# A change to a kernel

A Trainium2 kernel in Tile for eight cores. Each change is traced through the code before it is run; then its result is given, and at the end why.

## The inputs

From the reference program:

~~~python
D_MODEL = 1024
BATCH = 1
SEQ = 1024
DEPTH = 1
HEAD_DIM = 64
A_Q_HEADS = 8
A_KV_HEADS = 2
B_HEADS = 8
D_MIX = (A_Q_HEADS + B_HEADS) * HEAD_DIM
A_Q_W = A_Q_HEADS * HEAD_DIM
A_KV_W = A_KV_HEADS * HEAD_DIM
B_W = B_HEADS * HEAD_DIM
D_IN = A_Q_W + 2 * A_KV_W + 3 * B_W
WINDOW = 128
BLOCK = 128
ROT_DIMS = HEAD_DIM // 4
ROPE_THETA = 500000.0
GRID_W = 64
NA_ROWS_MAX = 8
NA_COLS = 16
N_EXPERTS = 32
TOP_K = 4
D_FF = 1024
SWIGLU_LIMIT = 7.0
SWIGLU_ALPHA = 1.702
MOE_BLOCK = 128
EPS = 1e-5
NEG = -1e30
kernel_name = "hybrid_swa_natten_moe_adaln"
_first_inputs = setup_float32
_narrow_inputs = setup_float32
_drawn_inputs = setup_float32
def setup_float32(seed: int = 0) -> dict:
    key = jax.random.key(0)
    ks = jax.random.split(key, 20)
    f32 = jnp.float32
    nrm = lambda k, shape, sc: jax.random.normal(k, shape, f32) * sc
    return {
        "x": nrm(ks[0], (BATCH, SEQ, D_MODEL), 1.0),
        "c": nrm(ks[1], (BATCH, D_MODEL), 1.0),
        "w_ada": nrm(ks[2], (DEPTH, D_MODEL, 6 * D_MODEL), D_MODEL ** -0.5),
        "b_ada": nrm(ks[3], (DEPTH, 6 * D_MODEL), 0.02),
        "w_in": nrm(ks[4], (DEPTH, D_MODEL, D_IN), D_MODEL ** -0.5),
        "sink": nrm(ks[5], (DEPTH, A_Q_HEADS), 1.0),
        "rpb": nrm(ks[6], (DEPTH, B_HEADS, 2 * NA_ROWS_MAX - 1, 2 * NA_COLS - 1), 0.5),
        "g_out_a": 1.0 + nrm(ks[7], (DEPTH, A_Q_W), 0.02),
        "g_out_b": 1.0 + nrm(ks[8], (DEPTH, B_W), 0.02),
        "w_out": nrm(ks[9], (DEPTH, D_MIX, D_MODEL), D_MIX ** -0.5),
        "w_router": nrm(ks[10], (DEPTH, D_MODEL, N_EXPERTS), D_MODEL ** -0.5),
        "b_router": nrm(ks[11], (DEPTH, N_EXPERTS), 0.01),
        "w_gate_up": nrm(ks[12], (DEPTH, N_EXPERTS, D_MODEL, 2 * D_FF), D_MODEL ** -0.5),
        "b_gate_up": nrm(ks[13], (DEPTH, N_EXPERTS, 2 * D_FF), 0.01),
        "w_down": nrm(ks[14], (DEPTH, N_EXPERTS, D_FF, D_MODEL), D_FF ** -0.5),
        "b_down": nrm(ks[15], (DEPTH, N_EXPERTS, D_MODEL), 0.01),
        "g_final": 1.0 + nrm(ks[16], (D_MODEL,), 0.02),
    }
def setup_float32(seed=0):
    import zlib
    import numpy as np
    out = dict(_first_inputs(seed))
    spreads = {}
    factors = {}
    for name, (base, spread) in spreads.items():
        noise = np.random.default_rng([zlib.crc32(name.encode()), seed]).standard_normal(out[name].shape)
        drawn = base * np.exp(spread * noise) if base else spread * noise
        out[name] = __import__('jax').numpy.asarray(drawn.astype(out[name].dtype))
    for name, factor in factors.items():
        out[name] = (out[name] * factor).astype(out[name].dtype)
    return out
def setup_float32(seed=0):
    out = dict(_narrow_inputs(seed))
    wider = {'sink': 6.69,
     'g_out_a': 3.14,
     'g_out_b': 3.15,
     'b_gate_up': 12.0,
     'b_down': 12.0,
     'g_final': 3.26}
    for name, times in wider.items():
        mean = out[name].mean()
        out[name] = (mean + times * (out[name] - mean)).astype(out[name].dtype)
    return out
def setup_float32(seed=0):
    import zlib
    import numpy as np
    out = dict(_drawn_inputs(seed))
    spreads = {}
    factors = {}
    for name, (base, spread) in spreads.items():
        noise = np.random.default_rng([zlib.crc32(name.encode()), seed]).standard_normal(out[name].shape)
        drawn = base * np.exp(spread * noise) if base else spread * noise
        out[name] = __import__('jax').numpy.asarray(drawn.astype(out[name].dtype))
    for name, factor in factors.items():
        out[name] = (out[name] * factor).astype(out[name].dtype)
    return out
def setup_inputs():
    return {k: jnp.asarray(v).astype(jnp.bfloat16) for k, v in setup_float32(0).items()}
~~~

## The kernel

This version passes the check below. Parts that the changes do not touch are left out, as marked.

~~~python
import numpy as np
import ml_dtypes
import concourse.bass as bass
import concourse.tile as tile
from concourse import mybir
from concourse.kernels.custom_comms.mesh import tile_mesh_allgather_device, tile_mesh_alltoall_device
BF = mybir.dt.bfloat16
F32 = mybir.dt.float32
ALU = mybir.AluOpType
ACTF = mybir.ActivationFunctionType
AX = mybir.AxisListType
RG = [list(range(8))]
NEG = -1e30
P = 128
# ... lines 15 to 20 left out
FP16 = mybir.dt.float16
I32 = mybir.dt.int32
U32 = mybir.dt.uint32
ET = mybir.EngineType
def consts_np():
# ... lines 26 to 28 left out
    cs, sn = np.cos(ang).astype(np.float32), np.sin(ang).astype(np.float32)
# ... lines 30 to 32 left out
    maskA = np.zeros((128, 384), np.float32)
    maskA[:, 0:128] = np.where(k >= q, 0, NEG)
    maskA[:, 256:384] = np.where(k <= q, 0, NEG)
    qq = np.arange(64)
    cst = np.clip(qq - 8, 0, 48)
    D = np.zeros((32, 64, 64), np.float32)
    for kk in range(64):
        for qv in range(64):
            if cst[qv] <= kk < cst[qv] + 16:
                D[kk - qv + 15, kk, qv] = 1.0
# ... lines 43 to 54 stand in the diff
    iota64 = np.tile(np.arange(64, dtype=np.float32), (128, 1))
    rpack = np.concatenate([tokid, trash, iota16, iota64], axis=1)
    R = np.zeros((32, 2, 8, 128), np.float32)
# ... lines 58 to 60 left out
    return (np.ascontiguousarray(f32pack), np.ascontiguousarray(bfpack),
            np.ascontiguousarray(D.reshape(32, 4096).astype(ml_dtypes.bfloat16)),
            np.ascontiguousarray(rpack), np.ascontiguousarray(rpack.astype(np.float16)), np.ascontiguousarray(R.reshape(32, 2048).astype(np.float16)))
# ... lines 64 to 69 left out
def colrow(nc, s, out, col, n):
    for h in range(0, n, 4):
# ... lines 72 to 74 left out
        nc.scalar.copy(out=out[:, h * P:(h + 4) * P], in_=gp[:].rearrange("p a b -> p (a b)"))
def phase_attention(tc, ins, s):
    nc = tc.nc
    cp, wp, ps, big = s.cp, s.wa, s.ps, s.big
    pid = s.pid
    ld, ld2 = nc.sync, nc.scalar
    f32p, bfp, Dt, rpk, rpk16, Rk = consts_np()
    wada = big.tile([P, 8, 6, P], BF, name="wada")
    hT = big.tile([P, 8, 1024], BF, name="hT")
    wqkv = big.tile([P, 8, 384], BF, name="wqkv")
# ... lines 85 to 93 stand in the diff
    Dm = big.tile([P, 4096], BF, name="Dm")
    c8 = cp.tile([8, P], BF, name="c8")
    ld2.dma_start(out=c8[:], in_=ins["c"][0, :].rearrange("(a p) -> a p", p=P))
    cf_t = nc.inline_tensor(f32p, name="cf_tab")
# ... lines 98 to 105 stand in the diff
    nc.scalar.activation(out=ct[:], in_=c8[:], func=ACTF.Exp, scale=-1.0)
    chain = []
    def paced(d, lag):
        if len(chain) >= lag:
            tc.add_manual_dep(d.ins, chain[-lag].ins.name, mybir.DependencyInfo(mybir.DependencyClass.Sync, mybir.DependencyReason.DATA), reason="pace")
        chain.append(d)
    wa_v = ins["w_ada"][0].rearrange("(k p) (s c) -> p k s c", p=P, s=6)
    def load_ada(sec):
        paced(ld.dma_start(out=wada[:, :, sec, :], in_=wa_v[:, :, sec, bass.ds(pid * P, P)]), 3)
# ... lines 115 to 118 left out
    for j in range(8):
        if j % 2 == 0:
            xt = big.tile([P, 2, 1024], BF, name=f"xt{j // 2}", tag=f"xt{j // 2}")
        paced(ld.dma_start(out=xt[:, j % 2, :], in_=ins["x"][0, j * P:(j + 1) * P, :]), 3)
        xts.append(xt[:, j % 2, :])
    win = ins["w_in"]
    kvh = pid // 4
    offs = [pid * 64, pid * 64 + 768, kvh * 64 + 512, pid * 64 + 1280, kvh * 64 + 640, pid * 64 + 1792]
    for g, o_ in enumerate(offs):
# ... lines 128 to 139 stand in the diff
    ld.dma_start(out=gouts[0:4, :], in_=ins["g_out_a"][0, :].rearrange("(a p) -> a p", p=P))
    ld.dma_start(out=gouts[4:8, :], in_=ins["g_out_b"][0, :].rearrange("(a p) -> a p", p=P))
    for sec in range(2, 6):
# ... lines 143 to 164 stand in the diff
    nc.vector.reciprocal(ct2[:], ct1[:])
    ca = wp.tile([8, P], F32, name="ca")
    nc.vector.tensor_mul(ca[:], ct2[:], c8[:])
    cps = ps.tile([P, 8], F32, name="cps", tag="mm")
    nc.tensor.transpose(cps[:], ca[:], identf[0:8, 0:8])
# ... lines 170 to 172 left out
    mod = cp.tile([P, 48], F32, name="mod")
# ... lines 174 to 187 left out
    def mod_use(h):
        s0, s1 = secs[h]
        sl = slice(8 * s0, 8 * s1)
# ... lines 191 to 197 left out
    for j in range(8):
        xt = xts[j]
        tp = ps.tile([P, 8, P], BF, name="tp", tag="tp")
# ... lines 201 to 212 left out
    s.mod, s.sc1 = mod, sc1
# ... lines 214 to 228 left out
    nc.scalar.copy(out=rowb[:], in_=rbp[:])
    gmb = big.tile([P, 1024], F32, name="gmb", tag="xt0")
    scb = big.tile([P, 1024], F32, name="scb", tag="xt1")
    shb = big.tile([P, 1024], F32, name="shb", tag="xt2")
    gT = cp.tile([P, 8], F32, name="gT")
    wr = Dm[:, 3072:3584].bitcast(F32).rearrange("p (k c) -> p k c", k=8)
    wrf = Dm[:, 3584:4096].bitcast(F32).rearrange("p (k c) -> p k c", k=8)
    br = cp.tile([P, 32], F32, name="br")
    def mod_rows():
        mod_use(1)
        nc.vector.tensor_scalar(out=mod[:, 32:40], in0=mod[:, 32:40], scalar1=1.0, scalar2=None, op0=ALU.add)
        mtp = ps.tile([32, P], F32, name="mtp", tag="tp")
        nc.tensor.transpose(mtp[:], mod[:, 16:48], identf)
        mts = big.tile([32, P], F32, name="mts")
# ... lines 243 to 256 stand in the diff
        for half in range(2):
            tb = ps.tile([P, 32, 16], F32, name="tb", tag="mm")
            for kk in range(32):
                for h in range(2):
                    nc.tensor.matmul(tb[64 * h:64 * h + 64, kk, 0:15], lhsT=Dv[:, half * 32 + kk, :], rhs=rpbT[:, :], start=True, stop=True)
            dst0 = T2b[0:64, :].rearrange("p (o k) -> p k o", k=64)
            nc.vector.tensor_scalar(out=dst0[:, half * 32:half * 32 + 32, :], in0=tb[0:64, :, 0:15], scalar1=8.0, scalar2=None, op0=ALU.mult)
# ... lines 264 to 271 stand in the diff
            nc.tensor.matmul(pj[:], lhsT=hT[:, k, j * P:(j + 1) * P], rhs=wq2[:, k, :], start=(k == 0), stop=(k == 7))
        nc.vector.scalar_tensor_tensor(out=qkv[:, j, :], in0=pj[:], scalar=rs[:, j:j + 1], in1=rowb[:], op0=ALU.mult, op1=ALU.add)
        xr = qkv[:, j, 0:256].rearrange("p (g c) -> p g c", g=2)
        t1 = wp.tile([P, 2, 16], F32, name="t1", tag="t1")
        t2 = wp.tile([P, 2, 16], F32, name="t2", tag="t2")
        nc.vector.tensor_mul(t1[:], xr[:, :, 0:16], rope[:, j:j + 1, 0:16].to_broadcast([P, 2, 16]))
        nc.vector.tensor_mul(t2[:, :, 0:8], xr[:, :, 8:16], rope[:, j:j + 1, 16:24].to_broadcast([P, 2, 8]))
        nc.vector.tensor_mul(t2[:, :, 8:16], xr[:, :, 0:8], rope[:, j:j + 1, 24:32].to_broadcast([P, 2, 8]))
        nc.vector.tensor_add(xr[:, :, 0:16], t1[:], t2[:])
    def qk_t(j):
        tq = ps.tile([P, 2, P], BF, name="tq", tag="tp")
# ... lines 283 to 302 stand in the diff
            Sb = SbA[actr[0] % 3]
# ... lines 304 to 357 stand in the diff
             ((A, 6), 7), ((A, 7), 7), ((B, 5), 7), ((B, 6), 7), ((B, 7), 7)]
    q_s, q_x, q_o = [u for u in units], [], []
    tail_x = [True]
    left = [8, 8]
    done_t = -1
    def unit_step():
        nonlocal q_s, q_x, q_o
        if q_s and q_s[0][1] <= done_t:
# ... lines 366 to 381 left out
    for step in range(40):
        if step < 8:
            proj(step)
            if step == 1:
                bias_tables()
            if step == 3:
                mod_part(1)
# ... lines 389 to 412 stand in the diff
    ta = big.tile([P, 1024], F32, name="ta")
    x2 = cp.tile([P, 1024], F32, name="x2")
    s2 = cp.tile([P, 2], F32, name="s2")
    xT = Dm[:, 0:2048].bitcast(F32).rearrange("p (k c) -> p k c", k=8)
    z = big.tile([P, 1024], F32, name="z", tag="xt3")
    for br_ in range(2):
        tp = ps.tile([P, 4, P], BF, name="tp", tag="tp")
        for g in range(4):
            nc.tensor.transpose(tp[:, g, :], orx[br_][:, 2 * g:2 * g + 2, :].rearrange("p r c -> p (r c)"), ident)
# ... lines 422 to 425 left out
    for br_ in range(2):
        for n in range(2):
            sl = slice(n * 512, (n + 1) * 512)
# ... lines 429 to 441 left out
    for n in range(2):
# ... lines 443 to 445 left out
        if n == 0:
            nc.scalar.copy(out=xT[:, 0:4, :], in_=xp[:])
        else:
            nc.vector.tensor_copy(out=xT[:, 4:8, :], in_=xp[:])
    s.x2 = x2
    nc.vector.tensor_mul(z[:, 512:1024], x2[:, 512:1024], scb[:, 512:1024])
    s2s = cp.tile([P, 1], F32, name="s2s")
    nc.gpsimd.tensor_add(s2s[:], s2[:, 0:1], s2[:, 1:2])
    r2 = cp.tile([P, 1], F32, name="r2")
    rsq(nc, wp, s, r2[:], s2s[:], 1.0 / 1024, 1e-5, 1)
# ... lines 456 to 462 stand in the diff
        nc.vector.scalar_tensor_tensor(out=h2[:, sl], in0=z[:, sl], scalar=r2[:], in1=shb[:, sl], op0=ALU.mult, op1=ALU.add)
    h2_half(0)
    L = cp.tile([P, 32], F32, name="L")
    nc.vector.scalar_tensor_tensor(out=L[:], in0=lg[:], scalar=r2[:], in1=br[:], op0=ALU.mult, op1=ALU.add)
# ... lines 467 to 469 left out
    nc.vector.tensor_scalar(out=nv[:], in0=v8[:, 0:1], scalar1=-1.0, scalar2=None, op0=ALU.mult)
# ... lines 471 to 475 left out
    nc.vector.scalar_tensor_tensor(out=gm[:], in0=L[:], scalar=v8[:, 3:4], in1=eL[:], op0=ALU.is_ge, op1=ALU.mult, accum_out=gs[:])
    gr = cp.tile([P, 1], F32, name="gr")
    nc.vector.reciprocal(gr[:], gs[:])
    G = cp.tile([P, 32], F32, name="G")
    nc.vector.tensor_scalar(out=G[:], in0=gm[:], scalar1=gr[:], scalar2=None, op0=ALU.mult)
    tile_mesh_allgather_device(tc, s.Ga[:], G[:], "R p e -> S p R e", replica_groups=RG)
# ... lines 482 to 500 stand in the diff
    Gl = rp.tile([P, 8, 8], F32, name="Gl")
    nc.vector.tensor_copy(out=Gl[:], in_=s.Ga[:, :, bass.ds((s.pid_dve // 2) * 8, 8)])
    Mb = rp.tile([P, 8, 8], BF, name="Mb")
    nc.vector.tensor_scalar(out=Mb[:], in0=Gl[:], scalar1=0.0, scalar2=None, op0=ALU.is_gt)
    pp = ps.tile([P, 8, 8], F32, name="posp", tag="mm")
    nc.tensor.matmul(pp[:], lhsT=s.U, rhs=Mb[:], start=True, stop=False)
    for j in range(7):
        nc.tensor.matmul(pp[:, j + 1:8, :], lhsT=s.ones[:], rhs=Mb[:, j:j + 1, :].to_broadcast([P, 7 - j, 8]), start=False, stop=(j == 6))
    cps = ps.tile([P, 8], F32, name="cntp", tag="mm")
# ... lines 510 to 529 left out
    def counts():
        cnt = rp.tile([P, 8], F32, name="cnt")
        nc.vector.tensor_copy(out=cnt[:], in_=cps[:])
        cnti = cp.tile([1, 32], I32, name="cnti")
        nc.vector.tensor_copy(out=cnti[:, 0:8], in_=cnt[0:1, :])
        nc.vector.tensor_scalar(out=cnti[:, 8:16], in0=cnt[0:1, :], scalar1=1.0, scalar2=512.0, op0=ALU.max, op1=ALU.min)
        c5 = rp.tile([1, 8], F32, name="c5")
        nc.vector.tensor_scalar(out=c5[:], in0=cnt[0:1, :], scalar1=-512.0, scalar2=1.0, op0=ALU.add, op1=ALU.max)
        nc.vector.tensor_scalar(out=cnti[:, 18:26], in0=c5[:], scalar1=512.0, scalar2=None, op0=ALU.min)
        nc.vector.tensor_reduce(out=cnti[:, 16:17], in_=cnt[0:1, 0:3], axis=AX.X, op=ALU.max)
        nc.vector.tensor_reduce(out=cnti[:, 17:18], in_=cnt[0:1, 3:8], axis=AX.X, op=ALU.max)
        ivd = rp.tile([P, 8, 8], F32, name="ivd")
        nc.vector.tensor_tensor(out=ivd[:], in0=s.rpk[:, 0:8].unsqueeze(1).to_broadcast([P, 8, 8]), in1=cnt[:].unsqueeze(2).to_broadcast([P, 8, 8]), op=ALU.is_ge)
        s.cnti, s.ivd = cnti, ivd
    s.counts = counts
def route_part(tc, s, e0, e1, hi=0, mid=None):
    nc = tc.nc
    ps, rp = s.ps, s.rp
    ne = e1 - e0
    es = slice(e0, e1)
    sh16, sh32 = [P, 8, ne, 16], [P, 8, ne, 32]
    tok16, iota16, iota64 = s.rpk16[:, 0:8], s.rpk16[:, 9:25], s.rpk16[:, 25:89]
    if hi == 0:
        nc.vector.tensor_tensor(out=s.Bo[:, :, es, :], in0=iota16.unsqueeze(1).unsqueeze(1).to_broadcast(sh16), in1=s.lof[:, :, es].unsqueeze(3).to_broadcast(sh16), op=ALU.is_equal)
        nc.vector.tensor_tensor(out=s.BB[:, :, es, 16:32], in0=s.Bo[:, :, es, :], in1=s.Gl[:, :, es].unsqueeze(3).to_broadcast(sh16), op=ALU.mult)
    nc.vector.tensor_tensor(out=s.A[:, :, es, :], in0=iota64[:, 32 * hi:32 * hi + 32].unsqueeze(1).unsqueeze(1).to_broadcast(sh32), in1=s.hif[:, :, es].unsqueeze(3).to_broadcast(sh32), op=ALU.is_equal)
    if hi == 0:
        nc.vector.tensor_tensor(out=s.BB[:, :, es, 0:16], in0=s.Bo[:, :, es, :], in1=tok16.unsqueeze(2).unsqueeze(2).to_broadcast(sh16), op=ALU.mult)
    Lp = ps.tile([32, ne, 32], F32, name="Lp", tag="mm")
    for e in range(e0, e1):
        for j in range(8):
            nc.tensor.matmul(Lp[:, e - e0, :], lhsT=s.BB[:, j, e, :], rhs=s.A[:, j, e, :], start=(j == 0), stop=(j == 7))
    if mid:
        mid()
    Ls = rp.tile([32, ne * 4, 8], FP16, name=f"Ls{e0}{hi}")
    nc.vector.tensor_copy(out=Ls[:].rearrange("p a b -> p (a b)"), in_=Lp[:].rearrange("p a b -> p (a b)"))
    idp = ps.tile([P, 2, ne * 4], F32, name="idp", tag="mm")
    Rv = s.Rk[:].rearrange("k (g r q) -> k g r q", g=2, r=8)
    for g in range(2):
        for r in range(8):
            nc.tensor.matmul(idp[:, g, :], lhsT=Rv[:, g, r, :], rhs=Ls[:, :, r], start=(r == 0), stop=(r == 7))
    cs_ = slice(4 * hi, 4 * hi + 4)
    nc.vector.scalar_tensor_tensor(out=s.idx[:, es, cs_], in0=s.ivd[:, es, cs_], scalar=s.rpk[:, 8:9], in1=idp[:, 0, :].rearrange("p (a b) -> p a b", b=4), op0=ALU.mult, op1=ALU.add)
    nc.vector.tensor_scalar(out=s.gsl[:, es, cs_], in0=idp[:, 1, :].rearrange("p (a b) -> p a b", b=4), scalar1=1.0 / 1.702, scalar2=None, op0=ALU.mult)
def phase_moe(tc, ins, s):
    nc = tc.nc
    cp, ps, mp = s.cp, s.ps, s.mp
    bgT = s.bgT
    xgb = s.xgb
    xgT, hid = s.xgT, s.hid
# ... lines 580 to 582 left out
    cs, ns, mxs = [], [], []
    def vals():
        why = "counts of 0/1 masks over 1024 tokens, clamped where they size an access"
        for out, lo, hi, mn, mx in ((cs, 0, 8, 0, 1024), (ns, 8, 16, 1, 512), (mxs, 16, 18, 0, 1024)):
            _, v = nc.values_load_multi_w_load_instructions(s.cnti[0:1, lo:hi], engs, min_val=mn, max_val=mx, skip_runtime_bounds_check_because=why)
# ... lines 588 to 590 left out
    def nest(c, lo, hi, base, fn):
        if lo >= hi:
            return
        with tc.If(c > base + P * lo):
# ... lines 595 to 601 stand in the diff
            col = seg * 4 + ch
            nc.gpsimd.indirect_dma_start(out=b[:], out_offset=None, in_=s.h2all[:, :], in_offset=bass.IndirectOffsetOnAxis(ap=s.idx[:, e, col:col + 1], axis=0), bounds_check=1151, oob_is_err=True)
        return one
    def gather_all(e):
        if e < 8:
            g = gather(e, 0)
            g(0)
            nest(cs[e], 1, 4, 0, g)
    def transp(e, seg):
        def one(ch):
            b = buf(e, seg, ch)
            tp = ps.tile([P, 8, P], BF, name="tp", tag="tp")
            for k in range(8):
                nc.tensor.transpose(tp[:, k, :], b[:, k * P:(k + 1) * P], s.ident)
            nc.vector.tensor_copy(out=xgT[e % 2][:, :, ch * P:(ch + 1) * P], in_=tp[:])
        return one
# ... lines 618 to 624 left out
        for i, eng in enumerate((nc.tensor, nc.scalar, nc.vector)):
# ... lines 626 to 643 left out
    def down(e, seg):
        wgu, wd = s.w(e)
        def one(ch):
            H = hid[e % 2]
            col = seg * 4 + ch
            y = s.wm.tile([P, 1024], BF, name="y", tag="y")
            for n in range(2):
                py = ps.tile([P, 512], F32, name="py", tag="o")
                for m in range(4):
                    nc.tensor.matmul(py[:], lhsT=H[:, m, ch * P:(ch + 1) * P], rhs=wd[:, m, n * 512:(n + 1) * 512], start=(m == 0), stop=(m == 3))
                nc.scalar.mul(out=y[:, n * 512:(n + 1) * 512], in_=py[:], mul=s.gsl[:, e, col:col + 1])
            sc = nc.gpsimd.indirect_dma_start(out=s.part[:, :], out_offset=bass.IndirectOffsetOnAxis(ap=s.idx[:, e, col:col + 1], axis=0), in_=y[:], in_offset=None, compute_op=ALU.add)
            if seg == 0:
                for o_ in scat.setdefault(e, []):
                    tc.declare_no_dep(sc.ins, o_.ins, reason="disjoint rows")
                scat[e].append(sc)
        return one
    route_part(tc, s, 0, 2, mid=vals)
# ... lines 662 to 685 stand in the diff
        ffn(0, ns[0])
        for e in range(8):
            if e + 1 < 8:
# ... lines 689 to 694 stand in the diff
            if e == 2:
                second(0, 3, mxs[0])
        second(3, 8, mxs[1])
    return run
# ... lines 699 to 720 stand in the diff
    st = s.big.tile([P, 1], F32, name="st")
    nc.gpsimd.tensor_add(st[:], s3[:, 0:1], s3[:, 1:2])
    r32 = s.big.tile([P, 1], F32, name="r32")
    rsq(nc, s.big, s, r32[:], st[:], 1.0 / 1024, 1e-5, 1)
# ... lines 725 to 731 stand in the diff
            eng = nc.sync if h == 0 else nc.scalar
            eng.dma_start(out=outs[0][0, h * 512:(h + 1) * 512, n * 512:(n + 1) * 512].rearrange("(r p) n -> p r n", p=P), in_=fall[:, n, 4 * h:4 * h + 4, :])
def kernel(tc, ins, outs):
    nc = tc.nc
    s = K()
    s.pid = nc.sync.partition_id()
    s.pid_dve = nc.vector.partition_id()
# ... lines 739 to 751 stand in the diff
            wgu = pool.tile([P, 8, 1024], BF, name=f"wgu{e}", tag=f"wgu{slot}")
            wd = pool.tile([P, 4, 1024], BF, name=f"wd{e}", tag=f"wd{slot}")
            pieces = []
            for gm in range(2):
                for kh in range(4):
                    pieces.append((wgu[:, 2 * kh:2 * kh + 2, gm * 512:(gm + 1) * 512], ins["w_gate_up"][0, e, 256 * kh:256 * kh + 256, bass.ds(half * 512 + gm * 1024, 512)].rearrange("(k p) n -> p k n", p=P)))
            for kh in range(4):
                pieces.append((wd[:, kh:kh + 1, :], ins["w_down"][0, e, bass.ds(half * 512 + kh * 128, 128), :].rearrange("(k p) n -> p k n", p=P)))
            for o_, i_ in pieces:
                d = nc.sync.dma_start(out=o_, in_=i_)
                if len(prev) >= 3:
                    tc.add_manual_dep(d.ins, prev[-3].ins.name, mybir.DependencyInfo(mybir.DependencyClass.Sync, mybir.DependencyReason.DATA), reason="pace")
                prev.append(d)
            wt[e] = (wgu, wd)
        s.w = lambda e: wt[e]
        s.Ga = cp.tile([P, 8, 32], F32, name="Ga")
        ones = cp.tile([P, P], BF, name="ones")
        nc.gpsimd.memset(ones[:], 1.0)
        s.ones = ones
        s.mhalf = cp.tile([P, 8], F32, name="mhalf")
        nc.gpsimd.memset(s.mhalf[:], -0.5)
# ... lines 773 to 780 stand in the diff
        def late_loads():
            for gm in range(2):
                for e in range(8):
# ... lines 784 to 790 stand in the diff
                nc.sync.dma_start(out=s.part[384 * j:384 * j + 384, :].rearrange("(p a) (b n) -> p (a b) n", p=P, b=2), in_=zz[:].unsqueeze(1).to_broadcast([P, 6, 512]))
            nc.sync.dma_start(out=s.h2all[1024:1152, :].rearrange("p (b n) -> p b n", b=2), in_=zz[:].unsqueeze(1).to_broadcast([P, 2, 512]))
            load_w(0, we, 0)
            load_w(1, we, 1)
        s.late_loads = late_loads
        def bias_gu():
            for gm in range(2):
                bp = s.ps.tile([P, 32], BF, name="bp", tag="tp")
# ... lines 799 to 832 stand in the diff
~~~

## The check

Each version is built for the chip and then run in the instruction-level simulator with its race detector on. The run must end, and the outputs must be finite and agree with the reference within bounds. A version can fail by a data race, a semaphore race, a deadlock, NaN or inf, wrong values, a read of memory that it has not written, or a refusal by the build. The simulator fills memory that was never written with NaN and refuses most reads of bytes that still belong to an earlier tile. Tile gives a tile its slot at its first write; tiles of one tag take their slots in the order in which the code first writes them, while other ready work may be reordered; a deadlock over slots is found when the kernel is built.

## Change 1, to the kernel above

~~~diff
--- before.py
+++ after.py
@@ -43,12 +43,10 @@
             else:
                 D[31, kk, qv] = 1.0
     ident = np.eye(128, dtype=np.float32)
-    sh1 = (q == k + 64).astype(np.float32)
-    sh2 = (q == k - 64).astype(np.float32)
     U = (q < k).astype(np.float32)
     tokid = (np.arange(8)[None, :] * 128 + np.arange(128)[:, None]).astype(np.float32)
     f32pack = np.concatenate([ident, rope], axis=1)
-    bfpack = np.concatenate([ident, maskA, sh1, sh2, U], axis=1).astype(ml_dtypes.bfloat16)
+    bfpack = np.concatenate([ident, U, maskA], axis=1).astype(ml_dtypes.bfloat16)
     slot = tokid.copy()
     trash = 1024 + np.arange(128, dtype=np.float32)[:, None]
     iota16 = np.tile(np.arange(16, dtype=np.float32), (128, 1))
@@ -85,9 +83,8 @@
     wq2 = big.tile([P, 8, 384], BF, name="wq2")
     qkv = big.tile([P, 8, 384], BF, name="qkv")
     qkT = big.tile([P, 2, 1024], BF, name="qkT")
-    vsh = big.tile([P, 7, 64], BF, name="vsh")
     T2b = big.tile([P, 960], BF, name="T2b")
-    T2s = big.tile([P, 512], BF, name="T2s")
+    T2s = big.tile([P, 576], BF, name="T2s")
     SbA = [big.tile([P, 385], F32, name=f"SbA{i}") for i in range(3)]
     rowb = big.tile([P, 384], F32, name="rowb")
     o = [big.tile([P, 8, 64], BF, name=f"o{i}") for i in range(2)]
@@ -98,8 +95,9 @@
     cf = cp.tile([P, 128], F32, name="cf")
     ld2.dma_start(out=cf[:], in_=cf_t[:, 0:128])
     cb_t = nc.inline_tensor(bfp, name="cb_tab")
-    cb = cp.tile([P, 896], BF, name="cb")
-    ld2.dma_start(out=cb[:, 0:128], in_=cb_t[:, 0:128])
+    cb = cp.tile([P, 256], BF, name="cb")
+    maskA = big.tile([P, 384], BF, name="maskA")
+    ld2.dma_start(out=cb[:], in_=cb_t[:, 0:256])
     bada = cp.tile([48, P], BF, name="bada")
     ld2.dma_start(out=bada[:], in_=ins["b_ada"][0, :].rearrange("(a p) -> a p", p=P))
     ct = wp.tile([8, P], F32, name="ct")
@@ -128,12 +126,12 @@
         paced(ld.dma_start(out=wqkv[:, :, g * 64:(g + 1) * 64], in_=win[0, :, bass.ds(o_, 64)].rearrange("(k p) n -> p k n", p=P)), 3)
     rcf = big.tile([P, 256], F32, name="rcf")
     ld2.dma_start(out=rcf[:], in_=cf_t[:, 128:384])
-    ld2.dma_start(out=cb[:, 128:896], in_=cb_t[:, 128:896])
+    ld2.dma_start(out=maskA[:], in_=cb_t[:, 256:640])
     rpbT = cp.tile([32, 15], BF, name="rpbT")
     nc.vector.memset(rpbT[:], NEG)
     with nc.allow_non_contiguous_dma(reason="tiny"):
         ld.dma_start(out=rpbT[0:31, :], in_=ins["rpb"][0, bass.ds(pid, 1), :, :].rearrange("a o m -> m (a o)"))
-    ld.dma_start(out=Dm[0:32, :], in_=nc.inline_tensor(Dt, name="d_tab")[:])
+    paced(ld.dma_start(out=Dm[0:32, :], in_=nc.inline_tensor(Dt, name="d_tab")[:]), 3)
     sinkb = cp.tile([P, 1], BF, name="sinkb")
     ld.dma_start(out=sinkb[:], in_=ins["sink"][0:1, bass.ds(pid, 1)].to_broadcast([P, 1]))
     gouts = cp.tile([8, P], BF, name="gouts")
@@ -143,22 +141,18 @@
         load_ada(sec)
     wo = big.tile([P, 8, 1024], BF, name="wo")
     for k in range(4):
-        ld.dma_start(out=wo[:, 2 * k:2 * k + 2, :], in_=ins["w_out"][0, 256 * k:256 * k + 256, :].rearrange("(r p) n -> p r n", p=P))
-    xown = cp.tile([P, 1024], BF, name="xown")
-    ld.dma_start(out=xown[:], in_=ins["x"][0, bass.ds(pid * P, P), :])
+        paced(ld.dma_start(out=wo[:, 2 * k:2 * k + 2, :], in_=ins["w_out"][0, 256 * k:256 * k + 256, :].rearrange("(r p) n -> p r n", p=P)), 3)
+    xown = big.tile([P, 1024], BF, name="xown")
+    paced(ld.dma_start(out=xown[:], in_=ins["x"][0, bass.ds(pid * P, P), :]), 3)
     wr_bf = big.tile([P, 8, 32], BF, name="wr_bf")
-    ld.dma_start(out=wr_bf[:], in_=ins["w_router"][0].rearrange("(k p) n -> p k n", p=P))
-    br_bf = cp.tile([P, 32], BF, name="br_bf")
+    paced(ld.dma_start(out=wr_bf[:], in_=ins["w_router"][0].rearrange("(k p) n -> p k n", p=P)), 3)
+    br_bf = big.tile([P, 32], BF, name="br_bf")
     ld.dma_start(out=br_bf[:], in_=ins["b_router"][0:1, :].to_broadcast([P, 32]))
-    s.bd = cp.tile([32, 1024], BF, name="bd")
-    ld.dma_start(out=s.bd[:], in_=ins["b_down"][0])
     s.late_loads()
     identf = cf[:]
     rope = rcf[:].rearrange("p (j c) -> p j c", j=8)
     ident = cb[:, 0:128]
-    maskA = cb[:, 128:512]
-    sh1, sh2 = cb[:, 512:640], cb[:, 640:768]
-    s.ident, s.identf, s.U = ident, identf, cb[:, 768:896]
+    s.ident, s.identf, s.U = ident, identf, cb[:, 128:256]
     ct1 = wp.tile([8, P], F32, name="ct1")
     nc.vector.tensor_scalar(out=ct1[:], in0=ct[:], scalar1=1.0, scalar2=None, op0=ALU.add)
     ct2 = wp.tile([8, P], F32, name="ct2")
@@ -243,14 +237,18 @@
         nc.vector.tensor_copy(out=mts[:], in_=mtp[:])
         scr = s.scr
         ld.dma_start(out=scr[:, :], in_=mts[:])
-        for i, dst in enumerate((gmb, shb, scb, s.gfb)):
+        for i, dst in enumerate((gmb, shb, scb)):
             ld.dma_start(out=dst[:], in_=scr[8 * i:8 * i + 8, :].rearrange("(o a) p -> o (a p)", o=1).to_broadcast([P, 1024]))
     def router_prep():
         nc.vector.tensor_mul(wr, wr_bf[:], mod[:, 32:40].unsqueeze(2).to_broadcast([P, 8, 32]))
         nc.vector.tensor_copy(out=wrf, in_=wr_bf[:])
+        bcp = ps.tile([32, 1], F32, name="bcp", tag="mm")
+        for k in range(8):
+            nc.tensor.matmul(bcp[:], lhsT=wrf[:, k, :], rhs=mod[:, 24 + k:25 + k], start=(k == 0), stop=(k == 7))
+        bcs = big.tile([32, 1], F32, name="bcs")
+        nc.vector.tensor_copy(out=bcs[:], in_=bcp[:])
         brp = ps.tile([P, 32], F32, name="brp", tag="mm")
-        for k in range(8):
-            nc.tensor.matmul(brp[:], lhsT=mod[:, 24 + k:25 + k].to_broadcast([P, P]), rhs=wrf[:, k, :], start=(k == 0), stop=(k == 7))
+        nc.tensor.matmul(brp[:], lhsT=bcs[:].to_broadcast([32, P]), rhs=identf[0:32, 0:32], start=True, stop=True)
         nc.vector.tensor_add(br[:], brp[:], br_bf[:])
     def bias_tables():
         Dv = Dm[0:32, :].rearrange("m (k q) -> m k q", q=64)
@@ -264,8 +262,10 @@
             dst1 = T2b[64:128, 64:960].rearrange("p (o k) -> p k o", k=64)
             nc.scalar.mul(out=dst1[:, half * 32:half * 32 + 32, :], in_=tb[64:128, :, 0:14], mul=8.0)
         nc.gpsimd.memset(T2b[64:128, 0:64], 0.0)
-        nc.gpsimd.tensor_copy(out=T2s[0:64, :], in_=T2b[0:64, 192:704])
-        nc.gpsimd.tensor_copy(out=T2s[64:128, :], in_=T2b[64:128, 256:768])
+        nc.gpsimd.memset(T2s[0:64, 512:576], NEG)
+        nc.gpsimd.memset(T2s[64:128, 0:64], NEG)
+        nc.gpsimd.tensor_copy(out=T2s[0:64, 0:512], in_=T2b[0:64, 192:704])
+        nc.gpsimd.tensor_copy(out=T2s[64:128, 64:576], in_=T2b[64:128, 256:768])
     def proj(j):
         pj = ps.tile([P, 384], F32, name="pj", tag="mm")
         for k in range(8):
@@ -283,20 +283,25 @@
         for g in range(2):
             nc.tensor.transpose(tq[:, g, :], qkv[:, j, g * P:(g + 1) * P], ident)
         nc.scalar.copy(out=qkT[:, :, j * P:(j + 1) * P], in_=tq[:])
-    def shifted(a, b):
-        pv = ps.tile([P, 7, 64], F32, name="pv", tag="mm")
-        nc.tensor.matmul(pv[:, a:b, :], lhsT=sh1, rhs=qkv[:, a:b, 320:384], start=True, stop=False)
-        nc.tensor.matmul(pv[:, a:b, :], lhsT=sh2, rhs=qkv[:, a + 1:b + 1, 320:384], start=False, stop=True)
-        nc.vector.tensor_copy(out=vsh[:, a:b, :], in_=pv[:, a:b, :])
     st_u = {}
     actr = [0]
+    def window(u):
+        br_, j = u
+        if br_ == 0:
+            lo, hi = max(0, j - 1), min(7, j + 1)
+            return lo, (hi - lo + 1) * P
+        if 2 <= j <= 5:
+            return j - 2, 576
+        return (0 if j < 2 else 4), 512
     def scores(u):
         br_, j = u
-        S = ps.tile([P, 512], F32, name="S", tag="mm")
+        blk, nk = window(u)
+        hp = slice(64 * br_, 64 * br_ + 64)
+        S = ps.tile([P, 1024], F32, name="S", tag="S")
+        for c0 in range(0, nk, 512):
+            c1 = min(c0 + 512, nk)
+            nc.tensor.matmul(S[:, c0:c1], lhsT=qkT[hp, 0, j * P:(j + 1) * P], rhs=qkT[hp, 1, blk * P + c0:blk * P + c1], start=True, stop=True)
         if br_ == 0:
-            lo, hi = max(0, j - 1), min(7, j + 1)
-            nk = (hi - lo + 1) * P
-            nc.tensor.matmul(S[:, 0:nk], lhsT=qkT[0:64, 0, j * P:(j + 1) * P], rhs=qkT[0:64, 1, lo * P:(hi + 1) * P], start=True, stop=True)
             mo = P if j == 0 else 0
             bias = maskA[:, mo:mo + nk]
             init = nsink[:]
@@ -304,54 +309,48 @@
             actr[0] += 1
             off, ne = 384 - nk, nk + 1
         else:
-            nk = 512
-            for h in range(2):
-                r = 2 * j + h
-                st = min(max(r - 4, 0), 8)
-                nc.tensor.matmul(S[64 * h:64 * h + 64, :], lhsT=qkT[64:128, 0, r * 64:(r + 1) * 64], rhs=qkT[64:128, 1, st * 64:st * 64 + 512], start=True, stop=True)
-            if 2 <= j <= 5:
+            if nk == 576:
                 bias = T2s[:]
             else:
-                r = 2 * j
-                st = min(max(r - 4, 0), 8)
-                bo = (st - r + 7) * 64
+                bo = (2 * blk - 2 * j + 7) * 64
                 bias = T2b[:, bo:bo + 512]
             init = -NEG
-            Sb = wp.tile([P, 512], F32, name="Sb", tag="Sb", bufs=3)
-            off, ne = 0, 512
+            Sb = wp.tile([P, 576], F32, name="Sb", tag="Sb")
+            off, ne = 0, nk
         nm = wp.tile([P, 1], F32, name="nm", tag="nm", bufs=3)
         nc.vector.tensor_tensor_reduce(out=Sb[:, off:off + nk], in0=S[:, 0:nk], in1=bias, scale=-0.125, scalar=init, op0=ALU.add, op1=ALU.min, accum_out=nm[:])
-        Pb = wp.tile([P, 513], BF, name="Pb", tag="Pb", bufs=4)
+        Pb = wp.tile([P, 577], BF, name="Pb", tag="Pb", bufs=4)
         den = wp.tile([P, 1], F32, name="den", tag="den", bufs=4)
         nc.scalar.activation(out=Pb[:, 0:ne], in_=Sb[:, off:off + ne], func=ACTF.Exp, bias=nm[:], scale=-1.0, accum_out=den[:])
         st_u[u] = [nk, Pb, den, None]
+    ctr = [0]
     def ptrans(u):
-        br_, j = u
         nk, Pb, den, _ = st_u[u]
-        pt = ps.tile([P, 4, P], BF, name="pt", tag="tp")
-        for b in range(nk // P):
+        pt = ps.tile([P, 5, P], BF, name="pt", tag="tp")
+        PT = wp.tile([P, 5, P], BF, name="PT", tag="PT", bufs=3)
+        eng = nc.scalar.copy if ctr[0] % 3 == 2 else nc.vector.tensor_copy
+        ctr[0] += 1
+        nf = nk // P
+        for b in range(nf):
             nc.tensor.transpose(pt[:, b, :], Pb[:, b * P:(b + 1) * P], ident)
-        PT = wp.tile([P, 4, P], BF, name="PT", tag="PT", bufs=3)
-        nc.vector.tensor_copy(out=PT[:, 0:nk // P, :], in_=pt[:, 0:nk // P, :])
+        if nk % P:
+            nc.tensor.transpose(pt[0:64, nf, :], Pb[:, nf * P:nf * P + 64], ident)
+        eng(out=PT[:, 0:nf, :], in_=pt[:, 0:nf, :])
+        if nk % P:
+            eng(out=PT[0:64, nf, :], in_=pt[0:64, nf, :])
         st_u[u][3] = PT
     def outp(u):
         br_, j = u
+        blk, nk = window(u)
         nk, Pb, den, PT = st_u[u]
         rd = wp.tile([P, 1], F32, name="rd", tag="rd", bufs=3)
         nc.vector.reciprocal(rd[:], den[:])
         O = ps.tile([P, 64], F32, name="O", tag="o")
-        if br_ == 0:
-            nb = nk // P
-            lo = max(0, j - 1)
-            for b in range(nb):
-                nc.tensor.matmul(O[:], lhsT=PT[:, b, :], rhs=qkv[:, lo + b, 256:320], start=(b == 0), stop=(b == nb - 1))
-        else:
-            for b in range(4):
-                for h in range(2):
-                    r = 2 * j + h
-                    st = min(max(r - 4, 0), 8)
-                    rhs = qkv[:, st // 2 + b, 320:384] if st % 2 == 0 else vsh[:, (st - 1) // 2 + b, :]
-                    nc.tensor.matmul(O[64 * h:64 * h + 64, :], lhsT=PT[:, b, 64 * h:64 * h + 64], rhs=rhs, start=(b == 0), stop=(b == 3))
+        c = 256 + 64 * br_
+        nb = (nk + P - 1) // P
+        for b in range(nb):
+            kp = min(P, nk - b * P)
+            nc.tensor.matmul(O[:], lhsT=PT[0:kp, b, :], rhs=qkv[0:kp, blk + b, c:c + 64], start=(b == 0), stop=(b == nb - 1))
         nc.scalar.mul(out=o[br_][:, j, :], in_=O[:], mul=rd[:])
     A, B = 0, 1
     units = [((A, 0), 1), ((A, 1), 2), ((A, 2), 3), ((B, 0), 3), ((B, 1), 3), ((A, 3), 4), ((B, 2), 4), ((A, 4), 5), ((A, 5), 6), ((B, 3), 6), ((B, 4), 6),
@@ -389,24 +388,21 @@
                 gps = ps.tile([P, 8], BF, name="gps", tag="tp")
                 nc.tensor.transpose(gps[:], gouts[:], ident[0:8, 0:8])
                 nc.vector.tensor_copy(out=gT[:], in_=gps[:])
-            if step == 6:
-                mod_rows()
-        if 2 <= step < 10:
-            qk_t(step - 2)
-            done_t = step - 2
-            if done_t == 4:
-                shifted(0, 4)
-            if done_t == 6:
-                shifted(4, 6)
-            if done_t == 7:
-                shifted(6, 7)
         unit_step()
-        if 6 <= step < 10:
+        if 5 <= step < 10:
             unit_step()
-        if step == 10:
+        if 1 <= step < 9:
+            qk_t(step - 1)
+            done_t = step - 1
+        if step == 9:
+            mod_rows()
+        if step == 11:
             router_prep()
         if not (q_s or q_x or q_o):
             break
+    wps = ps.tile([P, 512], F32, name="wps", tag="o")
+    for r in range(8):
+        nc.tensor.matmul(wps[:], lhsT=ident, rhs=wo[:, 0, 0:512], start=(r == 0), stop=(r == 7))
     so = cp.tile([P, 2], F32, name="so")
     ro2 = cp.tile([P, 2], F32, name="ro2")
     mT = Dm[:, 2048:3072].rearrange("p (k c) -> p k c", k=8)
@@ -456,7 +452,7 @@
     lg = ps.tile([P, 32], F32, name="lg", tag="mm")
     for k in range(8):
         nc.tensor.matmul(lg[:], lhsT=xT[:, k, :], rhs=wr[:, k, :], start=(k == 0), stop=(k == 7))
-    h2 = cp.tile([P, 1024], BF, name="h2")
+    h2 = big.tile([P, 1024], BF, name="h2")
     s.h2 = h2
     def h2_half(n):
         sl = slice(n * 512, (n + 1) * 512)
@@ -482,19 +478,12 @@
     tile_mesh_allgather_device(tc, s.h2all[0:1024, :], h2[:], "R p n -> S (R p) n", replica_groups=RG)
     silu0 = cp.tile([P, 1], F32, name="silu0")
     nc.scalar.activation(out=silu0[:], in_=nv[:], func=ACTF.Silu)
+    s.bias_gu()
     GT = cp.tile([32, P], BF, name="GT")
-    def bdown():
-        Gt = ps.tile([32, P], F32, name="Gt", tag="mm")
-        nc.tensor.transpose(Gt[:], G[:], identf)
-        nc.vector.tensor_copy(out=GT[:], in_=Gt[:])
-        for n in range(2):
-            sl = slice(n * 512, (n + 1) * 512)
-            yb = ps.tile([P, 512], F32, name="yb", tag="o")
-            nc.tensor.matmul(yb[:], lhsT=GT[:], rhs=s.bd[:, sl], start=True, stop=True)
-            zb = s.hid[1][:].rearrange("p a b -> p (a b)").bitcast(F32)[:, sl]
-            nc.vector.tensor_mul(zb, yb[:], s.gfb[:, sl])
-            nc.gpsimd.tensor_add(x2[:, sl], x2[:, sl], zb)
-    s.bdown = bdown
+    Gt = ps.tile([32, P], F32, name="Gt", tag="mm")
+    nc.tensor.transpose(Gt[:], G[:], identf)
+    nc.vector.tensor_copy(out=GT[:], in_=Gt[:])
+    s.GT = GT
 def route_common(tc, s):
     nc = tc.nc
     cp, ps, rp = s.cp, s.ps, s.rp
@@ -595,7 +584,7 @@
             fn(lo)
             nest(c, lo + 1, hi, base, fn)
     def buf(e, seg, ch):
-        return xgb[8 + ch] if seg else xgb[4 * (e % 2) + ch]
+        return xgb[8 + (e % 3)] if seg else xgb[4 * (e % 2) + ch]
     def gather(e, seg):
         def one(ch):
             b = buf(e, seg, ch)
@@ -662,24 +651,28 @@
     gather_all(0)
     gather_all(1)
     route_part(tc, s, 2, 8)
-    s.bdown()
-    s.bias_gu()
-    with tc.If(mxs[0] > 512):
-        route_part(tc, s, 0, 3, hi=1)
-    with tc.If(mxs[1] > 512):
-        route_part(tc, s, 3, 8, hi=1)
+    def second_prep(e0, e1, c):
+        with tc.If(c > 512):
+            route_part(tc, s, e0, e1, hi=1)
+            for e in range(e0, min(e1, e0 + 3)):
+                with tc.If(cs[e] > 512):
+                    gather(e, 1)(0)
     def second(e0, e1, c):
         with tc.If(c > 512):
             for e in range(e0, e1):
                 with tc.If(cs[e] > 512):
                     n2 = nc.values_load(s.cnti[0:1, 18 + e:19 + e], nd, min_val=1, max_val=512)
-                    for ch in range(4):
-                        gather(e, 1)(ch)
-                    for ch in range(4):
-                        transp(e, 1)(ch)
+                    g, t, d = gather(e, 1), transp(e, 1), down(e, 1)
+                    if e >= e0 + 3:
+                        g(0)
+                    t(0)
+                    def more(ch):
+                        g(ch)
+                        t(ch)
+                    nest(cs[e], 1, 4, 512, more)
                     ffn(e, n2)
-                    for ch in range(4):
-                        down(e, 1)(ch)
+                    d(0)
+                    nest(cs[e], 1, 4, 512, d)
     def run():
         transp_all(0)
         gather_all(2)
@@ -689,6 +682,10 @@
                 transp_all(e + 1)
                 ffn(e + 1, ns[e + 1])
             gather_all(e + 3)
+            if e == 0:
+                second_prep(0, 3, mxs[0])
+            if e == 5:
+                second_prep(3, 8, mxs[1])
             d = down(e, 0)
             d(0)
             nest(cs[e], 1, 4, 0, d)
@@ -699,22 +696,28 @@
 def phase_final(tc, ins, outs, s):
     nc = tc.nc
     cp, ps = s.cp, s.ps
+    gfb = s.big.tile([P, 1024], F32, name="gfb")
+    gfin = s.big.tile([P, 1024], BF, name="gfin")
+    bd = s.big.tile([32, 1024], BF, name="bd")
+    nc.sync.dma_start(out=bd[:], in_=ins["b_down"][0])
+    nc.sync.dma_start(out=gfb[:], in_=s.scr[24:32, :].rearrange("(o a) p -> o (a p)", o=1).to_broadcast([P, 1024]))
+    nc.sync.dma_start(out=gfin[:], in_=ins["g_final"][:].unsqueeze(0).to_broadcast([P, 1024]))
     prx = s.big.tile([P, 2, 8, 512], BF, name="prx")
     fall = s.big.tile([P, 2, 8, 512], BF, name="fall")
     x3 = s.big.tile([P, 1024], F32, name="x3")
     s3 = s.big.tile([P, 2], F32, name="s3")
+    wps = ps.tile([P, 512], F32, name="wps", tag="o")
+    for r in range(24):
+        nc.tensor.matmul(wps[:], lhsT=s.ident, rhs=s.Ga[:].rearrange("p a b -> p (a b)").bitcast(BF)[:, 0:512], start=(r == 0), stop=(r == 23))
     for n in range(2):
         tile_mesh_alltoall_device(tc, prx[:, n], s.part[0:1024, n * 512:(n + 1) * 512], "R (S p) n -> S p R n", replica_groups=RG)
     for n in range(2):
-        if n == 0:
-            wps = ps.tile([P, 512], F32, name="wps", tag="o")
-            for r in range(16):
-                nc.tensor.matmul(wps[:], lhsT=s.ident, rhs=s.gfin[:, 0:512], start=(r == 0), stop=(r == 15))
         yp = ps.tile([P, 512], F32, name="yp", tag="mm")
+        nc.tensor.matmul(yp[:], lhsT=s.GT[:], rhs=bd[:, n * 512:(n + 1) * 512], start=True, stop=False)
         for r in range(8):
-            nc.tensor.matmul(yp[:], lhsT=s.ident, rhs=prx[:, n, r, :], start=(r == 0), stop=(r == 7))
+            nc.tensor.matmul(yp[:], lhsT=s.ident, rhs=prx[:, n, r, :], start=False, stop=(r == 7))
         sl = slice(n * 512, (n + 1) * 512)
-        nc.vector.tensor_mul(x3[:, sl], yp[:], s.gfb[:, sl])
+        nc.vector.tensor_mul(x3[:, sl], yp[:], gfb[:, sl])
         nc.vector.tensor_add(x3[:, sl], x3[:, sl], s.x2[:, sl])
         junk = s.big.tile([P, 512], BF, name=f"junk3{n}")
         nc.scalar.activation(out=junk[:], in_=x3[:, sl], func=ACTF.Square, accum_out=s3[:, n:n + 1])
@@ -725,7 +728,7 @@
     fin = s.big.tile([P, 1024], BF, name="fin")
     for n in range(2):
         sl = slice(n * 512, (n + 1) * 512)
-        nc.vector.scalar_tensor_tensor(out=fin[:, sl], in0=x3[:, sl], scalar=r32[:], in1=s.gfin[:, sl], op0=ALU.mult, op1=ALU.mult)
+        nc.vector.scalar_tensor_tensor(out=fin[:, sl], in0=x3[:, sl], scalar=r32[:], in1=gfin[:, sl], op0=ALU.mult, op1=ALU.mult)
         tile_mesh_allgather_device(tc, fall[:, n], fin[:, sl], "R p n -> S p R n", replica_groups=RG)
     for n in range(2):
         for h in range(2):
@@ -739,13 +742,14 @@
     s.h2all = nc.dram_tensor("h2all", [1152, 1024], BF)
     s.part = nc.dram_tensor("part", [1152, 1024], BF)
     half = s.pid % 2
-    with tc.manual_schedule(engines={ET.PE, ET.Activation, ET.DVE, ET.Pool}), tc.sbuf_pool(name="cp", bufs=1) as cp, tc.psum_pool(name="ps", bufs=2) as ps, tc.sbuf_pool(name="we", bufs=1) as we:
+    with tc.manual_schedule(engines={ET.PE, ET.Activation, ET.DVE, ET.Pool}), tc.sbuf_pool(name="cp", bufs=1) as cp, tc.sbuf_pool(name="we", bufs=1) as we:
         s.cp = cp
         class PS:
             def tile(self, shape, dt, name=None, tag=None):
-                n = {"mm": 4, "tp": 2, "o": 2}[tag]
-                return ps.tile(shape, dt, name=name, tag=tag, bufs=n)
+                n = s.psb[tag]
+                return s.psp.tile(shape, dt, name=name, tag=tag, bufs=n)
         s.ps = PS()
+        s.psb = {"mm": 2, "tp": 2, "o": 2, "S": 1}
         wt = {}
         prev = []
         def load_w(e, pool, slot):
@@ -773,8 +777,6 @@
         s.bgT = cp.tile([P, 2, 32], F32, name="bgT")
         s.rpk = cp.tile([P, 9], F32, name="rpk")
         s.rpk16 = cp.tile([P, 89], FP16, name="rpk16")
-        s.gfb = cp.tile([P, 1024], F32, name="gfb")
-        s.gfin = cp.tile([P, 1024], BF, name="gfin")
         s.scr = nc.dram_tensor("scr", [32, P], F32)
         brs = [cp.tile([32, P], BF, name=f"bgr{gm}") for gm in range(2)]
         _, _, _, rpk, rpk16, Rk = consts_np()
@@ -784,7 +786,6 @@
                     nc.sync.dma_start(out=brs[gm][4 * e:4 * e + 4, :], in_=ins["b_gate_up"][0, e, bass.ds(half * 512 + gm * 1024, 512)].rearrange("(m p) -> m p", p=P))
             nc.sync.dma_start(out=s.rpk[:], in_=nc.inline_tensor(np.ascontiguousarray(rpk[:, 0:9]), name="rpk_tab")[:])
             nc.sync.dma_start(out=s.rpk16[:], in_=nc.inline_tensor(rpk16, name="rpk16_tab")[:])
-            nc.sync.dma_start(out=s.gfin[:], in_=ins["g_final"][:].unsqueeze(0).to_broadcast([P, 1024]))
             zz = s.big.tile([P, 512], BF, name="zz")
             nc.gpsimd.memset(zz[:], 0.0)
             for j in range(3):
@@ -799,34 +800,35 @@
                 nc.tensor.transpose(bp[:], brs[gm][:], s.ident[0:32, 0:32])
                 nc.vector.tensor_copy(out=s.bgT[:, gm, :], in_=bp[:])
         s.bias_gu = bias_gu
-        with tc.sbuf_pool(name="biga", bufs=1) as big, tc.sbuf_pool(name="wa", bufs=2) as wa:
+        with tc.psum_pool(name="psa", bufs=2) as s.psp, tc.sbuf_pool(name="biga", bufs=1) as big, tc.sbuf_pool(name="wa", bufs=2) as wa:
             s.wa = wa
             s.big = big
             phase_attention(tc, ins, s)
-        with tc.sbuf_pool(name="wl", bufs=1, reuse_waits="tile") as wl, tc.sbuf_pool(name="mp", bufs=1, reuse_waits="tile") as mp:
-            s.mp = mp
-            for e in range(2, 5):
-                load_w(e, wl, e)
-            s.xgb = [mp.tile([P, 1024], BF, name=f"xgb{i}") for i in range(8)]
-            s.tmp = [[mp.tile([P, 512], BF, name=f"{nm}{i}") for i in range(2)] for nm in ("g", "u", "t")]
-            for t in s.tmp[1] + s.tmp[2]:
-                nc.scalar.copy(out=t[:], in_=s.h2[:, 0:512])
-            xgT = [mp.tile([P, 8, 512], BF, name=f"xgT{i}") for i in range(2)]
-            hid = [mp.tile([P, 4, 512], BF, name=f"hid{i}") for i in range(2)]
-            s.xgT, s.hid = xgT, hid
-            with tc.sbuf_pool(name="rp", bufs=1, reuse_waits="tile") as rp:
-                s.rp = rp
-                s.Rk = rp.tile([32, 2048], FP16, name="Rk")
-                nc.sync.dma_start(out=s.Rk[:], in_=nc.inline_tensor(Rk, name="rk_tab")[:])
-                route_common(tc, s)
-                s.counts()
-                for e in range(5, 8):
-                    load_w(e, we if e < 7 else wl, e - 5)
-                moe = phase_moe(tc, ins, s)
-            with tc.sbuf_pool(name="wm", bufs=4, reuse_waits="tile") as wm:
-                s.wm = wm
-                s.xgb += [wm.tile([P, 1024], BF, name=f"xgx{i}", bufs=1) for i in range(4)]
-                moe()
-        with tc.sbuf_pool(name="bigc", bufs=1) as big:
-            s.big = big
-            phase_final(tc, ins, outs, s)
+        s.psb = {"mm": 4, "tp": 2, "o": 2}
+        with tc.psum_pool(name="psm", bufs=2) as s.psp:
+            with tc.sbuf_pool(name="wl", bufs=1, reuse_waits="tile") as wl, tc.sbuf_pool(name="mp", bufs=1, reuse_waits="tile") as mp:
+                s.mp = mp
+                for e in range(2, 5):
+                    load_w(e, wl, e)
+                s.xgb = [mp.tile([P, 1024], BF, name=f"xgb{i}") for i in range(8)]
+                s.tmp = [[mp.tile([P, 512], BF, name=f"{nm}{i}") for i in range(2)] for nm in ("g", "u", "t")]
+                for t in s.tmp[1] + s.tmp[2]:
+                    nc.scalar.copy(out=t[:], in_=s.ones[:, 0:1].to_broadcast([P, 512]))
+                xgT = [mp.tile([P, 8, 512], BF, name=f"xgT{i}") for i in range(2)]
+                hid = [mp.tile([P, 4, 512], BF, name=f"hid{i}") for i in range(2)]
+                s.xgT, s.hid = xgT, hid
+                with tc.sbuf_pool(name="rp", bufs=1, reuse_waits="tile") as rp:
+                    s.rp = rp
+                    s.Rk = rp.tile([32, 2048], FP16, name="Rk")
+                    nc.sync.dma_start(out=s.Rk[:], in_=nc.inline_tensor(Rk, name="rk_tab")[:])
+                    route_common(tc, s)
+                    s.counts()
+                    for e in range(5, 8):
+                        load_w(e, we if e < 7 else wl, e - 5)
+                    with tc.sbuf_pool(name="wm", bufs=3, reuse_waits="tile") as wm:
+                        s.wm = wm
+                        s.xgb += [wm.tile([P, 1024], BF, name=f"xgx{i}", bufs=1) for i in range(3)]
+                        phase_moe(tc, ins, s)()
+            with tc.sbuf_pool(name="bigc", bufs=1) as big:
+                s.big = big
+                phase_final(tc, ins, outs, s)
~~~

### Trace

1. The diff in order.
   - Constants: `bfpack` becomes ident, U, maskA (640 columns); sh1 and sh2 go.
   - Tiles: `vsh` goes, `T2s` grows to 576, `cb` shrinks to 256, `maskA` gets its own tile.
   - Loads: Dm, wo, xown and wr_bf join the paced chain; xown, br_bf and h2 move to `big`; bd, gfb and gfin leave `cp`.
   - `mod_rows` moves to step 9 and `router_prep` to step 11, with a two-stage bias product.
   - Attention B: one 576-key window in S `[P,1024]`, five-block `pt`/`PT`, and no shifted V.
   - Warm-up matmuls `wps` follow the attention loop; `bias_gu` and GT move to the end of attention.
   - MoE: `second_prep`, three xgx buffers, rp kept open beside wm, y with 3 slots.
   - Final: bd enters through the yp group; gfb is read from scr; a new `wps` reads `s.Ga`.
   - PSUM: pools psa and psm with separate bank counts.

2. PSUM banks. Does psa fit? mm 2 + tp 2 + o 2, plus S at 1024*4 = 4096 B = 2 banks, makes 8. In psm, 4+2+2 = 8. `pt` is 5*128*2 = 1280 B, inside one bank. The S matmuls write 0:512 and 512:576, so each stays in one bank, each with start=True. The vector read of 576 columns spans two banks, which the Trainium skill (advanced details page) allows for one instruction. Closed.

3. Window indices, branch B.
   - j=2: blk 0, rows 4 and 5 start at key rows 0 and 1, covering rows 0..8 = 576 keys.
   - j=5: blk 3, keys 384..959; the last block is 3+4 = 7 with kp=64, so it stays inside qkv.
   - j=0: blk 0, bo = 448, slice 448:960. j=7: blk 4, bo = 64.
   - Partitions 0:64 use T2s 0:512 with NEG at 512:576; partitions 64:128 use 64:576 with NEG at 0:64. Every byte of T2s is written.
   - A NEG pad entry becomes about +1.25e29 after scale -0.125, the running min ignores it, and Exp of minus that is 0.
   
   `pt[0:64, 4, :]` is written and copied, and the matmul reads only `PT[0:64, 4, :]`. Values and coverage hold.

4. Are keys ready? `unit_step` in step s now runs before `qk_t(s-1)`, so done_t there is s-2, as before. (B,2) requires 4 and reads keys up to 575, block 4. (B,3) requires 6 and reads up to 703, block 5. (B,4) reads up to 831, block 6. Closed.

5. Can the loop break before step 11 and skip `router_prep`? The body of `unit_step` is partly left out; the printed test takes `q_s[0]`, so one score per call is taken. Scores: steps 3 and 4 take one each, steps 5 to 9 two each, giving 12 of 16. Four units remain at step 10, so step 11 is reached. `mod_rows` at 9 precedes it, and `mod_use(1)` inside it precedes the reads of mod[:,24:40].

6. Router bias. bcp[c] = sum over k of wrf^T·mod, a `[32,1]` result. bcs broadcast to `[32,128]` times `identf[0:32,0:32]` gives bcs[c] on every partition. Same quantity as before; shapes are legal.

7. Moved names. `cb[:,128:256]` is U and `cb_t[:,256:640]` is maskA, matching the new pack. `s.h2` was read by the tmp fill, which now reads `s.ones`, written by memset. `bias_gu` reads brs, loaded by `late_loads` earlier. GT is written before `s.GT = GT`. gfb reads scr rows 24:32, which hold mod columns 40:48 after the transpose of 16:48, as the removed fourth loop entry did. Closed.

8. b_down. `yp` begins with GT × bd, start=True, K=32, M=128, covering all 512 columns; eight ident matmuls add with start=False. Then x3 = yp*gfb + x2, equal to the former x2 + yb*gfb sum. Only one group touches that bank. Closed.

9. Second segments. xgb now has 11 entries, and buf index 8 + e%3 is at most 10. The prep gathers e0..e0+2 use three distinct buffers; e=6 reuses 8 after e=3 in program order. The conditions in `second_prep` and `second` match. Routed load averages 128 tokens per expert, so counts above 512 are unlikely. `Ls{e0}{hi}` names differ on each call.

10. Space. rp now coexists with wm, but wm drops from 16384 to 12288 B. Leaving `cp`: cb 1280, xown 2048, h2 2048, bd 2048, gfb 4096, gfin 2048, br_bf 64 = 13632 B. The old peak was at least cp + wm at 16384; the new one is cp - 13632 + 12288 + rp. The printed rp tiles and BB, A, Bo are about 16.5 KB, giving about cp + 15.2 KB, below the old peak. Some rp shapes are left out; the comparison holds for this estimate.

11. First `wps`, after the loop: rhs `wo[:,0,0:512]` is loaded finite bf16, lhsT is ident. The result is unread but finite.

12. Second `wps`, in `phase_final`: `rhs=s.Ga[:].rearrange("p a b -> p (a b)").bitcast(BF)[:, 0:512]`. Who wrote Ga? The allgather of G, `[P,8,32]` F32: 256 floats per partition, so all 512 bf16 halves are written and the extent is legal. What values do the halves hold? High halves are zeros or ordinary gates. Low halves are the lower 16 mantissa bits of each float.
    - G is `gm*gr`, an exp times a reciprocal, so a nonzero gate has essentially arbitrary low bits.
    - A bf16 pattern whose bits 14..7 are all ones is inf or NaN. For arbitrary bits that is 1 in 256.
    - Nonzero gates: 1024 tokens × 4 = 4096, all inside this tile. About 16 halves are expected to be inf or NaN; the chance of none is about e^-16.

13. Does ident contain it? The matmul sums over 128 partitions. For a column holding inf at partition k, every output row other than k forms 0*inf = NaN. So wps gains whole NaN columns on the first trip r=0 and keeps them through r=23. Large finite halves near 3e38 can overflow as well under 24 additions.

14. Does NaN reach an output? No line reads this wps, and yp is another tile whose first matmul has start=True and overwrites. The outputs stay finite. The instruction itself, however, reads non-finite operands and writes NaN into PSUM, where the former warm-up used `s.gfin`, ordinary numbers. The outcome rests on a check of values along the way.

15. Weighing. Indices, banks, masks, moved loads and bias arithmetic close on printed lines. The one fault found is the bit-reinterpreted gate tile feeding a matmul: near certain by the numbers, on every schedule, harmless to the outputs but non-finite on the way. The forecast is that the simulator stops on NaN or inf at the final warm-up; the remaining chance is that an unread PSUM tile goes unexamined.

Verdict before the run: it produces NaN or inf (chance of passing: 30 in 100).

### Result

The version produced NaN or inf.

~~~text
concourse.bass_interp.WorkerFailure: Worker process crashed during simulation: 1 (exit code 1), 2 (exit code 1), 3 (exit code 1), 4 (exit code 1), 5 (exit code 1), 6 (exit code 1), 7 (exit code 1), 8 (exit code 1)
Worker 1 raised bass_rust.NonfiniteError: Ga_106 has 15 nan elements, 0.02288818359375%
(The other workers' errors are in this exception's `raised`, and on stderr.)
~~~

## Trying a fix

Step 12 found it: worker 1's 15 nan elements are 0.02288818359375% of 128*512, exactly the bf16 view of `Ga` in the second `wps`. The repair needs an operand written as finite bf16 and still live; `s.ones`, in `cp`, is both and keeps the warm-up.

~~~diff
--- before.py
+++ after.py
@@ -709,5 +709,5 @@
     wps = ps.tile([P, 512], F32, name="wps", tag="o")
     for r in range(24):
-        nc.tensor.matmul(wps[:], lhsT=s.ident, rhs=s.Ga[:].rearrange("p a b -> p (a b)").bitcast(BF)[:, 0:512], start=(r == 0), stop=(r == 23))
+        nc.tensor.matmul(wps[:], lhsT=s.ident, rhs=s.ones[:, 0:1].to_broadcast([P, 512]), start=(r == 0), stop=(r == 23))
     for n in range(2):
         tile_mesh_alltoall_device(tc, prx[:, n], s.part[0:1024, n * 512:(n + 1) * 512], "R (S p) n -> S p R n", replica_groups=RG)
~~~

Every product is now 0 or 1, and each `wps` element ends at 24, so neither operand nor result is non-finite. No space or PSUM bank is added, and `cp` stays open. The column broadcast as a moving operand is a new form here, though `ones` is broadcast so for the tmp fill. The larger risk is a race or wrong value in the final phase that the early stop hid. Chance of passing: 83 in 100.

The patched version passed the check.

The run confirms that nothing but this operand stopped the version under the check; the patched version was not run on a chip. The patch cures the fault: `s.ones` is written and read as bf16. It keeps the 24 matmuls and gives up only the gates as their data. The new `gfin` tile, also bf16, could serve instead, but the warm-up would then wait for its load.

## Why change 1 failed

The rule, from the message: the simulator raises `NonfiniteError` when a matmul's operand, in the dtype it is read as, holds NaN, whether or not the product is used. Before the change the warm-up read `s.gfin`, a bf16 tile loaded as bf16. No printed line reads this `wps`. On a chip (not run) the NaN sums would stay in an unread PSUM tile; only the checker objects.

The trace in hindsight. The forecast was right. Step 12 decided it: its estimate of about 16 stands against 15 reported. Step 10's "16384 to 12288 B" holds: four y slots of 2048 B plus four xgx tiles of 2048 B were 16384, and three of each are 12288. Its rp total of "about 16.5 KB" rested in part on left-out shapes, a guess, as the step says. Step 5 rested on the left-out body of `unit_step`. The open doubt in step 15, whether an unread PSUM tile is examined, did not decide the run: the message names the tile that was read. The pass of the patched version bears out, in the simulator, what steps 2 to 11 conclude about the result, not each count or estimate in them.

To carry over. When a filler matmul borrows a float32 tile through a bitcast to bf16, check what the low halves decode to: arbitrary mantissa bits give NaN patterns that this checker refuses even if the product is unread.
